# A change to a kernel

A Trainium2 kernel in raw Bass for eight cores. Each change is traced through the code before it is run; then its result is given, and at the end why.

## The inputs

From the reference program:

~~~python
D_MODEL = 1024
BATCH = 8
SEQ = 2048
DEPTH = 1
DEC_BATCH = 128
DEC_SEQ = 1
PAST_LEN = 16384
D_MIX = 2 * D_MODEL
SSD_WIDTH = (3 * D_MIX) // 4
SSD_HEAD_DIM = 64
SSD_HEADS = SSD_WIDTH // SSD_HEAD_DIM
SSD_GROUPS = 4
SSD_HEADS_PER_GROUP = SSD_HEADS // SSD_GROUPS
SSD_STATE = 64
SSD_CONV_W = 4
SSD_CHUNK = 128
CONV_DIM = SSD_WIDTH + 2 * SSD_GROUPS * SSD_STATE
POOL_WIDTH = D_MIX - SSD_WIDTH
POOL_WINDOWS = (2, 4, 8, 16)
POOL_GROUPS = len(POOL_WINDOWS)
POOL_GROUP_DIM = POOL_WIDTH // POOL_GROUPS
POOL_MAX = max(POOL_WINDOWS)
D_FF = 128 * ((8 * D_MODEL // 3 + 127) // 128)
FFN_CONV_W = 3
IN_COLS = SSD_WIDTH + CONV_DIM + SSD_HEADS + POOL_WIDTH
EPS = 1e-6
def setup_inputs(seed: int = 0) -> dict:
    key = jax.random.key(seed)
    ks = jax.random.split(key, 24)
    f32 = jnp.float32
    L = DEPTH
    def nrm(k, shape, scale):
        return jax.random.normal(k, shape, f32) * scale
    dt0 = jnp.exp(jax.random.uniform(ks[10], (L, SSD_HEADS), f32, math.log(1e-3), math.log(1e-1)))
    return {
        "x_prompt": nrm(ks[0], (BATCH, SEQ, D_MODEL), 1.0),
        "x_sample": nrm(ks[1], (DEC_BATCH, DEC_SEQ, D_MODEL), 1.0),
        "state_ssm": nrm(ks[2], (L, DEC_BATCH, SSD_HEADS, SSD_HEAD_DIM, SSD_STATE), 0.1),
        "state_conv": nrm(ks[3], (L, DEC_BATCH, SSD_CONV_W - 1, CONV_DIM), 1.0),
        "state_pool": nrm(ks[4], (L, DEC_BATCH, POOL_MAX - 1, POOL_WIDTH), 1.0),
        "state_ffn_conv": nrm(ks[5], (L, DEC_BATCH, FFN_CONV_W - 1, 2 * D_FF), 1.0),
        "norm1_w": 1.0 + nrm(ks[6], (L, D_MODEL), 0.02),
        "w_in": nrm(ks[7], (L, D_MODEL, IN_COLS), D_MODEL ** -0.5),
        "conv_w": nrm(ks[8], (L, SSD_CONV_W, CONV_DIM), SSD_CONV_W ** -0.5),
        "conv_b": nrm(ks[9], (L, CONV_DIM), 0.02),
        "dt_bias": dt0 + jnp.log(-jnp.expm1(-dt0)),
        "a_log": jnp.log(jax.random.uniform(ks[11], (L, SSD_HEADS), f32, 1.0, 16.0)),
        "d_skip": 1.0 + nrm(ks[12], (L, SSD_HEADS), 0.1),
        "ssd_norm_w": 1.0 + nrm(ks[13], (L, SSD_WIDTH), 0.02),
        "pool_w": nrm(ks[14], (L, POOL_GROUPS, POOL_GROUP_DIM, POOL_GROUP_DIM), POOL_GROUP_DIM ** -0.5),
        "pool_scale": 1.0 + nrm(ks[15], (L, POOL_WIDTH), 0.1),
        "w_out": nrm(ks[16], (L, D_MIX, D_MODEL), D_MIX ** -0.5),
        "norm2_w": 1.0 + nrm(ks[17], (L, D_MODEL), 0.02),
        "w_up": nrm(ks[18], (L, D_MODEL, 2 * D_FF), D_MODEL ** -0.5),
        "ffn_conv_w": nrm(ks[19], (L, FFN_CONV_W, 2 * D_FF), FFN_CONV_W ** -0.5),
        "ffn_conv_b": nrm(ks[20], (L, 2 * D_FF), 0.02),
        "w_down": nrm(ks[21], (L, D_FF, D_MODEL), D_FF ** -0.5),
        "final_norm_w": 1.0 + nrm(ks[22], (D_MODEL,), 0.02),
    }
~~~

## The kernel

This version passes the check below. Parts that the changes do not touch are left out, as marked.

~~~python
import contextlib
import numpy as np
import concourse.bass as bass
import concourse.mybir as mybir
from concourse.bass_utils import run_bass_kernel_spmd
F32 = mybir.dt.float32
BF16 = mybir.dt.bfloat16
AF = mybir.ActivationFunctionType
ALU = mybir.AluOpType
AX = mybir.AxisListType
NCORES = 8
D = 1024
SEQ = 2048
NS = 16
H = 24
P = 64
NST = 64
G = 4
SSDW = 1536
CONVD = 2048
POOLW = 512
DFF = 2816
INC = 4120
EPS = 1e-6
T1 = 256
T2 = 512
NT1 = SEQ // T1
NT2 = SEQ // T2
NEGBIG = -30000.0
class Signal:
    def __init__(self, nc, stack, name, table, step=1):
        self.sem = stack.enter_context(nc.semaphore(name))
        self.table = table.setdefault(name, {})
        self.step = step
        self.count = 0
    def did(self, *event):
        self.count += self.step
        self.table[event] = self.count
        return self.sem, self.step
    def after(self, *event):
        return self.sem, self.table.get(event, 1)
    def total(self):
        return self.sem, max(self.table.values(), default=1)
def bc(ap, shape):
    return ap.to_broadcast(list(shape))
def build_pass(table):
    nc = bass.Bass("TRN2", target_bir_lowering=False)
    def dram(name, shape, kind, dt=F32):
        return nc.dram_tensor(name, list(shape), dt, kind=kind).ap()
    EI, EO = "ExternalInput", "ExternalOutput"
# ... lines 51 to 90 left out
    def signal(name, step=1):
        return Signal(nc, st, name, table, step)
    def sb(stack, name, shape, dt=F32):
        return stack.enter_context(nc.sbuf_tensor(name, list(shape), dt))
    ps = st.enter_context(nc.psum_tensor("ps", [128, 8, 512], F32))
# ... lines 96 to 113 left out
    def cw(k, c):
        return vecA[:, 16 + k * 16 + c:17 + k * 16 + c]
    def cb(c):
        return vecA[:, 80 + c:81 + c]
    def fw(k, c):
        return vecB[:, k * 44 + c:k * 44 + c + 1]
    def fb(c):
        return vecB[:, 132 + c:133 + c]
    const_made = signal("const_made")
    const_dve = signal("const_dve")
# ... lines 124 to 183 left out
    y_st = [signal(f"y_st{j}", 16) for j in range(2)]
    f_norm_act = signal("f_norm_act")
    f_hn_tr = signal("f_hn_tr")
    f_hn_dve = signal("f_hn_dve")
    up_mm = signal("up_mm")
    up_act = signal("up_act")
    up_dve = signal("up_dve")
    up_pool = signal("up_pool")
    dn_mm = signal("dn_mm")
    dn_act = signal("dn_act")
    dn_dve = signal("dn_dve")
    stf_ld = signal("stf_ld", 16)
# ... lines 196 to 198 left out
    smp_up_act = signal("smp_up_act")
# ... lines 200 to 208 left out
    WA = sb(ws, "WA", [128, 8 * INC + 16 * D], BF16)
# ... lines 210 to 249 left out
    PC = 16
    NIT = 3 * (P // PC)
# ... lines 252 to 258 left out
    with nc.Block() as block:
# ... lines 260 to 354 left out
        def _(e):
            def rstd(col, n, rows, ev):
                e.activation(col, col, AF.Ln, scale=1.0 / n, bias=eps_t[0:rows, :]).then_inc(*smp_act.did(ev, "ln"))
                e.wait_ge(*smp_act.after(ev, "ln"))
                e.activation(col, col, AF.Exp, scale=-0.5).then_inc(*smp_act.did(ev, "rstd"))
            e.wait_ge(*bc_in.total())
            e.activation(a_bc[:], a_bc[:], AF.Exp).then_inc(*const_act.did("a"))
            e.wait_ge(*xs_in_ld.after("norm"))
            e.activation(junk[0:NS, :], xs_in[:], AF.Square, accum_out=ssq[0:NS, 2:3]).then_inc(*smp_act.did("sq"))
            e.wait_ge(*const_dve.after("eps"))
            e.wait_ge(*smp_act.after("sq"))
            rstd(ssq[0:NS, 2:3], D, NS, "norm")
            e.wait_ge(*smp_act.after("norm", "rstd"))
# ... lines 368 to 401 left out
            for g in range(4):
                if g:
                    e.wait_ge(*smp_act.after("ysq", g - 1))
                e.activation(junk[0:NS, 0:384], y_tok[:, g * 384:(g + 1) * 384], AF.Square,
                             accum_out=ssq4[0:NS, g:g + 1]).then_inc(*smp_act.did("ysq", g))
            e.wait_ge(*smp_act.after("ysq", 3))
            rstd(ssq4[0:NS, :], 384, NS, "y")
# ... lines 409 to 413 left out
        def _(e):
# ... lines 415 to 438 left out
            def bcw(k):
                return bc(cw3[:, k, :].unsqueeze(2), [128, 16, NS])
            e.wait_ge(*smp_act.after("Rs"))
            e.tensor_tensor(accs[:], Rs[:], bcw(3), ALU.mult).then_inc(*smp_dve.did("acc", 3))
# ... lines 443 to 505 left out
        def _(e):
# ... lines 507 to 544 left out
            for which, src in (("tok_raw", Rs), ("tok_xbc", xa_s)):
                if which == "tok_xbc":
                    e.wait_ge(*smp_act.after("xa"))
                for q4 in range(4):
                    if (which, q4) not in (("tok_raw", 0), ("tok_raw", 1)):
                        e.wait_ge(*smp_act.after("tok_raw" if which == "tok_raw" or q4 < 2 else "tok_xbc", (q4 - 2) % 4))
                    for q in range(4):
                        t = e.transpose(ps[0:NS, q4 % 2, q * 128:(q + 1) * 128], src[:, q4 * 4 + q, :], ident[:])
# ... lines 553 to 602 left out
    V = sb(pst, "V", [128, 4, 15 + T1])
    SA = [sb(pst, f"SA{g}", [128, 15 + T1]) for g in range(4)]
    SB = [None] + [sb(pst, f"SB{g}", [128, 15 + T1]) for g in range(1, 4)]
# ... lines 606 to 625 left out
    L = 15 + T1
    CBANK = (3, 4, 7)
    SUMS = []
    WIN = []
# ... lines 630 to 638 left out
    LASTSUM = [0, 2, 5, 9]
    HB = 8
    def b3(v):
        return bc(v.unsqueeze(2), [128, H, P])
    def chunks():
        return [(ti, j) for ti in range(NT1) for j in range(2)]
    with nc.Block() as block:
        def mixer_out(e, ti):
            for j in range(2):
                tok0 = ti * T1 + j * 128
                if ti:
                    e.wait_ge(*x2_st[j].after(ti - 1))
                e.dma_start(out=xres[j][:], in_=x_p[tok0:tok0 + 128, :]).then_inc(*xres_ld[j].did(ti))
                e.wait_ge(*res_dve.after(ti, j, 1))
                e.dma_start(out=x2s[tok0:tok0 + 128, :], in_=xres[j][:]).then_inc(*x2_st[j].did(ti))
        def pool_sum(e, ti, n):
            g, step, lo, src, dst = SUMS[n]
            e.wait_ge(*v_copy.after(ti, g))
            if step > 1:
                e.wait_ge(*win_pool.after(ti, "sum", n - 1))
            elif ti:
                e.wait_ge(*win_pool.after(ti, "shift", g))
            e.tensor_tensor(dst[:, lo:L], src[:, lo:L], src[:, lo - step:L - step],
                            ALU.add).then_inc(*win_pool.did(ti, "sum", n))
        def norm_tile(e, ti):
            for j in range(2):
                sq = ssq[:, j:j + 1]
                if j:
                    e.wait_ge(*norm_act.after(ti, 0, "xn"))
                e.wait_ge(*xin_ld[j].after(ti))
                e.activation(junk[:], xin[j][:], AF.Square, accum_out=sq).then_inc(*norm_act.did(ti, j, "sq"))
                e.wait_ge(*norm_act.after(ti, j, "sq"))
                e.activation(sq, sq, AF.Ln, scale=1.0 / D, bias=eps_t[:]).then_inc(*norm_act.did(ti, j, "ln"))
                e.wait_ge(*norm_act.after(ti, j, "ln"))
                e.activation(sq, sq, AF.Exp, scale=-0.5).then_inc(*norm_act.did(ti, j, "rstd"))
                e.wait_ge(*norm_act.after(ti, j, "rstd"))
                e.activation(xin[j][:], xin[j][:], AF.Copy, scale=sq).then_inc(*norm_act.did(ti, j, "xn"))
        def chan_silu(e, ti, c):
            accp = ps[:, CBANK[c % 3], 0:T1]
            e.wait_ge(*conv_dve.after(ti, c, 2))
            if c < 14:
                if c >= 4:
                    e.wait_ge(*chan_tr.after(ti, c - 4))
                elif ti:
                    e.wait_ge(*chan_tr.after(ti - 1, 12 + c if c < 2 else 8 + c))
                    if c < 2:
# ... lines 685 to 690 left out
        def chan_tok(e, ti, c):
            if c < 12 and c % 2 == 0:
                e.wait_ge(*chan_tr.after(ti, c))
                if ti:
                    e.wait_ge(*ssd_pool.after(ti - 1, 1, "xw"))
                e.activation(x_tok[:, :, c * 128:(c + 1) * 128],
                             ps[:, 5 + c % 2, 0:T1].rearrange("p (j t) -> p j t", j=2),
                             AF.Copy).then_inc(*chan_act.did(ti, c, "tok"))
        def act_chunk(e, ti, j):
            tsl = slice(j * 128, (j + 1) * 128)
            last = ti == NT1 - 1 and j == 1
            e.wait_ge(*ssd_dve.after(ti, j, "dend"))
            e.activation(cdec, ps[:, 6, 32:32 + H], AF.Exp).then_inc(*ssd_act.did(ti, j, "cdec"))
# ... lines 704 to 706 left out
            e.activation(eacum, acum, AF.Exp).then_inc(*ssd_act.did(ti, j, "eacum"))
            if j == 0 and ti + 1 < NT1:
                norm_tile(e, ti + 1)
            e.wait_ge(*ssd_mm.after(ti, j, "z", 2))
# ... lines 711 to 720 left out
            for g in range(2):
                if g:
                    e.wait_ge(*y_act.after(ti, j, "sq", 0))
                e.activation(junk[:, 0:384], ybuf[:, g * 384:(g + 1) * 384], AF.Square,
                             accum_out=ssq4[:, g:g + 1]).then_inc(*y_act.did(ti, j, "sq", g))
            e.wait_ge(*y_dve.after(ti, j, "sq", 3))
            e.wait_ge(*y_act.after(ti, j, "sq", 1))
            e.activation(ssq4[:], ssq4[:], AF.Ln, scale=1.0 / 384, bias=eps_t[:]).then_inc(*y_act.did(ti, j, "ln"))
            e.wait_ge(*y_act.after(ti, j, "ln"))
# ... lines 730 to 741 left out
        def hn_evict(e, ti, banks):
            for j in range(2):
                for half in range(2):
                    e.wait_ge(*hn_tr.after(ti, j, half))
                    e.tensor_tensor(hnT[ti % 2][:, half * 4:half * 4 + 4, j * 128:(j + 1) * 128],
                                    ps[:, banks[half], :].rearrange("p (k t) -> p k t", k=4),
                                    bc(n1w[:, half * 4:half * 4 + 4].unsqueeze(2), [128, 4, 128]),
                                    ALU.mult).then_inc(*hn_dve.did(ti, j, half))
        def chan_evict(e, ti, c):
            src = ps[:, 5 + c % 2, 0:T1].rearrange("p (j t) -> p j t", j=2)
            if c < 12 and c % 2:
                e.wait_ge(*chan_tr.after(ti, c))
                if ti:
                    e.wait_ge(*ssd_pool.after(ti - 1, 1, "xw"))
                e.tensor_copy(x_tok[:, :, c * 128:(c + 1) * 128], src).then_inc(*chan_dve.did(ti, c))
            elif c >= 12:
                e.wait_ge(*chan_tr.after(ti, c))
                if ti == 0:
# ... lines 760 to 763 left out
        def residual(e, ti, j, banks):
            e.wait_ge(*xres_ld[j].after(ti))
            for hh in range(2):
                e.wait_ge(*out_mm.after(ti, j, hh))
                e.tensor_tensor(xres[j][:, hh * 512:(hh + 1) * 512], ps[:, banks[hh], :],
                                xres[j][:, hh * 512:(hh + 1) * 512], ALU.add).then_inc(*res_dve.did(ti, j, hh))
        def dve_chunk(e, ti, j):
# ... lines 771 to 790 left out
            for k in range(6):
                for h in range(4 * k, 4 * k + 4):
                    e.wait_ge(*ssd_act.after(ti, j, "E", h))
                    if k >= 2 and h == 4 * k:
                        e.wait_ge(*ssd_mm.after(ti, j, "ydiag", k - 2))
                    e.tensor_tensor(Mh[h % HB][:], Eh[h % HB][:], CBsb[:, h // 6, :],
# ... lines 797 to 802 left out
            for g in (2, 3):
                if g == 3:
                    e.wait_ge(*y_dve.after(ti, j, "sq", 2))
                e.scalar_tensor_tensor(junkB[:], ybuf[:, g * 384:(g + 1) * 384], 1.0, ybuf[:, g * 384:(g + 1) * 384],
                                       ALU.mult, ALU.mult, accum_out=ssq4[:, g:g + 1]).then_inc(*y_dve.did(ti, j, "sq", g))
            e.wait_ge(*y_act.after(ti, j, "rstd"))
            for g in (1, 3):
                e.tensor_scalar(ybuf[:, g * 384:(g + 1) * 384], ybuf[:, g * 384:(g + 1) * 384], ssq4[:, g:g + 1], None,
                                ALU.mult).then_inc(*y_dve.did(ti, j, "yn", g))
            if j == 0 and ti + 1 < NT1:
                hn_evict(e, ti + 1, (6, 7))
            if j == 1:
# ... lines 815 to 832 left out
        def hn_transpose(e, ti, banks):
            for j in range(2):
                e.wait_ge(*norm_act.after(ti, j, "xn"))
                for half in range(2):
                    if j:
                        e.wait_ge(*hn_dve.after(ti, 0, half))
                    for i in range(4):
                        kc = half * 4 + i
                        t = e.transpose(ps[:, banks[half], i * 128:(i + 1) * 128], xin[j][:, kc * 128:(kc + 1) * 128], ident[:])
                    t.then_inc(*hn_tr.did(ti, j, half))
        def chan_transpose(e, ti, c):
            if c < 2:
                e.wait_ge(*v_copy.after(ti, c + 2))
            else:
                e.wait_ge(*(chan_act.after(ti, c - 2, "tok") if c % 2 == 0 else chan_dve.after(ti, c - 2)))
            e.wait_ge(*chan_act.after(ti, c, "silu"))
            for jx in range(2):
                t = e.transpose(ps[:, 5 + c % 2, jx * 128:(jx + 1) * 128], xsT[c % 4][:, jx * 128:(jx + 1) * 128], ident[:])
            t.then_inc(*chan_tr.did(ti, c))
        def out_proj(e, ti, j, banks):
            for hh in range(2):
                for kc in range(16):
                    m = e.matmul(ps[:, banks[hh], :], ycatT[:, kc, j * 128:(j + 1) * 128],
                                 w_out_sb[:, kc, hh * 512:(hh + 1) * 512], start=kc == 0, stop=kc == 15)
                m.then_inc(*out_mm.did(ti, j, hh))
        def pe_chunk(e, ti, j):
            hT = hnT[ti % 2]
            tsl = slice(j * 128, (j + 1) * 128)
            first = ti == 0 and j == 0
            e.wait_ge(*ssd_dve.after(ti, j, "dtA"))
            e.wait_ge(*(win_act.after(ti, 3) if j == 0 else ssd_dve.after(ti, 0, "state", 0)))
# ... lines 864 to 870 left out
            for g3 in range(3):
                if j == 0 and g3 < 2 and ti:
                    e.wait_ge(*res_dve.after(ti - 1, 1, g3))
                elif j == 0 and g3 == 2:
                    e.wait_ge(*dt_dve.after(ti, 1))
                elif j == 1:
                    e.wait_ge(*y_dve.after(ti, 0, "gated"))
                for kc in range(8):
# ... lines 879 to 910 left out
            e.wait_ge(*ssd_act.after(ti, j, "E", 23))
            if j == 0 and ti + 1 < NT1:
                hn_transpose(e, ti + 1, (6, 7))
            if j == 1:
# ... lines 915 to 923 left out
            for jj in range(2):
                if j == 0 and ti + 1 < NT1:
                    e.wait_ge(*hn_dve.after(ti + 1, 1, jj))
                elif j == 1:
                    e.wait_ge(*res_dve.after(ti, 0, jj))
                for a in range(2):
# ... lines 930 to 936 left out
        def decay_mm(e, ti, j, k):
            if k == 0:
                e.wait_ge(*ssd_act.after(ti, j, "cdec"))
                e.wait_ge(*ssd_dve.after(ti, j, "dtA_lo"))
            elif k == 1:
                e.wait_ge(*ssd_act.after(ti, j, "cb"))
            else:
                e.wait_ge(*ssd_act.after(ti, j, "E", 4 * (k - 2) + 3))
            for h in range(4 * k, 4 * k + 4):
                A = ps[:, 6 + k % 2, (h % 4) * 128:(h % 4 + 1) * 128]
# ... lines 947 to 950 left out
        def ydiag_mm(e, ti, j, k):
            for h in range(4 * k, 4 * k + 4):
                col = h * 64
                yo = ps[:, col // 512, col % 512:col % 512 + 64]
                e.wait_ge(*ssd_dve.after(ti, j, "M", h))
                e.matmul(yo, Mh[h % HB][:], x_tok[:, j, col:col + 64], start=False, stop=False, skip_group_check=True)
                m = e.matmul(yo, Dmat[:, h, :], x_tok[:, j, col:col + 64], start=False, stop=h % 8 == 7, skip_group_check=True)
            m.then_inc(*ssd_mm.did(ti, j, "ydiag", k))
# ... lines 959 to 985 left out
        def _(e):
# ... lines 987 to 993 left out
            for ti in range(NT1):
# ... lines 995 to 1000 left out
                for c in range(16):
                    R = Rst[c % 2]
                    if ti or c >= 2:
                        e.wait_ge(*conv_dve.after(*((ti, c - 2) if c >= 2 else (ti - 1, c + 14)), 2))
                        e.wait_ge(*conv_pool.after(*((ti, c - 2) if c >= 2 else (ti - 1, c + 14)), "save"))
                    e.tensor_copy(R[:, 0:3], halo[:, c, :]).then_inc(*conv_pool.did(ti, c, "load"))
                    e.wait_ge(*conv_act.after(ti, c, "raw"))
                    e.wait_ge(*conv_pool.after(ti, c, "load"))
                    e.tensor_copy(halo[:, c, :], R[:, T1:T1 + 3]).then_inc(*conv_pool.did(ti, c, "save"))
                    if todo:
                        pool_sum(e, ti, todo.pop(0))
# ... lines 1012 to 1027 left out
        def _(e):
            norm_tile(e, 0)
            for ti in range(NT1):
# ... lines 1031 to 1046 left out
                for c in range(16):
                    R = Rst[c % 2]
                    accp = ps[:, CBANK[c % 3], 0:T1]
                    e.wait_ge(*proj_mm.after(ti, "xbc", c))
                    if ti or c >= 2:
                        e.wait_ge(*conv_dve.after(*((ti, c - 2) if c >= 2 else (ti - 1, c + 14)), 2))
                        e.wait_ge(*conv_pool.after(*((ti, c - 2) if c >= 2 else (ti - 1, c + 14)), "save"))
                    e.activation(R[:, 3:3 + T1], accp, AF.Copy).then_inc(*conv_act.did(ti, c, "raw"))
                    e.activation(accp, accp, AF.Identity, scale=cw(3, c), bias=cb(c)).then_inc(*conv_act.did(ti, c, "tap"))
# ... lines 1056 to 1079 left out
        def _(e):
# ... lines 1081 to 1083 left out
            for ti in range(NT1):
# ... lines 1085 to 1088 left out
                for c in range(16):
                    R = Rst[c % 2]
# ... lines 1091 to 1122 left out
        def _(e):
            hn_transpose(e, 0, (0, 1))
            for ti in range(NT1):
# ... lines 1126 to 1134 left out
                for c in range(4):
                    col = 3608 + c * 128
                    if c >= 2:
                        e.wait_ge(*v_copy.after(ti, c - 2))
                    elif ti:
                        e.wait_ge(*(y_dve.after(ti - 1, 1, "ycat", 2) if c == 0 else ssd_dve.after(ti - 1, 1, "state", 0)))
                    for kc in range(8):
# ... lines 1142 to 1144 left out
                for c in range(16):
                    col = SSDW + c * 128
                    if c >= 3:
                        e.wait_ge(*(chan_act.after(ti, c - 3, "silu")))
                    elif ti:
                        e.wait_ge(*(y_dve.after(ti - 1, 1, "ycat", 0), y_act.after(ti - 1, 1, "ycat", 3),
                                    ssd_dve.after(ti - 1, 1, "state", 1))[c])
                    for kc in range(8):
                        m = e.matmul(ps[:, CBANK[c % 3], 0:T1], w_in_sb[:, kc, col:col + 128], hT[:, kc, :],
                                     start=kc == 0, stop=kc == 7)
                    m.then_inc(*proj_mm.did(ti, "xbc", c))
                    if c >= 2:
                        chan_transpose(e, ti, c - 2)
                e.wait_ge(*win_dve.after(ti))
                for g in range(4):
                    e.wait_ge(*chan_dve.after(ti, 12 + g // 2))
                    e.matmul(ps[:, 5 + g // 2, (g % 2) * T1:(g % 2 + 1) * T1], pw16[:, g, :],
                             mT16[:, g, :]).then_inc(*pool_mm.did(ti, g))
                for j in range(2):
                    pe_chunk(e, ti, j)
            for q in range(4):
                if q < 2:
                    e.wait_ge(*ssd_dve.after(NT1 - 1, 1, "state", q))
                else:
                    e.wait_ge(*tail_act.after("conv", q - 2))
                e.wait_ge(*conv_pool.total())
                for i in range(4):
                    t = e.transpose(ps[0:3, 6 + q % 2, i * 128:(i + 1) * 128], halo[:, q * 4 + i, :], ident[:])
                t.then_inc(*tail_pe.did("conv", q))
            e.wait_ge(*tail_act.after("conv", 2))
            for i in range(4):
                t = e.transpose(ps[0:15, 6, i * 128:(i + 1) * 128], V[:, i, T1:T1 + 15], ident[:])
            t.then_inc(*tail_pe.did("pool"))
            for q in range(6):
                e.wait_ge(*(res_dve.after(NT1 - 1, 1, q) if q < 2 else tail_act.after("state", q - 2)))
                e.transpose(ps[:, q % 2, 0:128], H32[:, q * 128:(q + 1) * 128], ident[:]).then_inc(*tail_pe.did("state", q))
    pst.close()
    ws.close()
    fst = contextlib.ExitStack()
    w_up_sb = sb(fst, "w_up_sb", [128, 8, 2 * DFF], BF16)
    w_dn_sb = sb(fst, "w_dn_sb", [128, 22, D], BF16)
    w_up_v = w_up.rearrange("(k p) c -> p k c", p=128)
    halo2 = sb(fst, "halo2", [128, 44, 2])
    ssq2 = sb(fst, "ssq2", [128, 8])
    hn2T = sb(fst, "hn2T", [128, 8, T2], BF16)
    hnS = sb(fst, "hnS", [128, 8, NS], BF16)
    R = sb(fst, "R", [128, 4, 2 + T2])
    A = sb(fst, "A", [128, 4, T2])
    actT = sb(fst, "actT", [128, 22, T2], BF16)
    actS = sb(fst, "actS", [128, 22, NS], BF16)
    xb = sb(fst, "xb", [128, 2, D])
    xr = sb(fst, "xr", [128, 2, D])
    uraw = sb(fst, "uraw", [128, 44 * NS])
    junk2 = sb(fst, "junk2", [128, D], BF16)
    stf_in = xr[:].rearrange("p a b -> p (a b)")[:, 0:11 * 128].rearrange("p (q c) -> p q c", q=11)
    stfT = xb[:].rearrange("p a b -> p (a b)")[:, 0:44 * NS * 2]
    stfV = stfT.rearrange("p (c b k) -> p c b k", c=44, b=NS)
    Aflat = A[:].rearrange("p a b -> p (a b)")
    SW = 22 * NS
    accS = [Aflat[:, 0:SW], Aflat[:, SW:2 * SW]]
    tmpS = Aflat[:, 2 * SW:3 * SW]
    rows_s = Aflat[:, 3 * SW:3 * SW + 768].rearrange("p (i c) -> p i c", i=6)
    rows_p = Aflat[:, 3 * SW + 768:3 * SW + 896]
    UPB = []
    for g4 in range(6):
        lo, hi = 4 * g4, min(22, 4 * g4 + 4)
        UPB += [(lo, hi), (22 + lo, 22 + hi)]
    up_block = {cc: b for b, (lo, hi) in enumerate(UPB) for cc in range(lo, hi)}
    LAST = NT2 - 1
    SJ = 4
    def norm_blocks(t):
        return [(j, 128) for j in range(4)] + ([(SJ, NS)] if t == LAST else [])
    def Rt(half, fc):
        return R[:, 2 * half + fc % 2, :]
    def At(half, fc):
        return A[:, 2 * half + fc % 2, :]
    def dn_bank(j):
        return 6 if j % 2 == 0 else 4
    def c3(v):
        return v.rearrange("p (c b) -> p c b", c=22)
    with nc.Block() as block:
        def load_rows(e, t, j):
            n = 128 if j < SJ else NS
            if j >= 2:
                e.wait_ge(*f_hn_tr.after(t, j - 2, 1))
            elif t:
                e.wait_ge(*f_hn_tr.after(t - 1, j + 2, 1))
            r0 = t * T2 + j * 128
            e.dma_start(out=xb[0:n, j % 2, :], in_=x2s[r0:r0 + n, :]).then_inc(*xb_ld[j % 2].did(t, j))
        def load_residual(e, t, j):
            n = 128 if j < SJ else NS
            if j >= 2:
                e.wait_ge(*y_st[j % 2].after(t, j - 2))
            elif t == LAST:
                e.wait_ge(*stf_tr.after(10))
            elif t:
                e.wait_ge(*y_st[j].after(t - 1, j + 2))
            r0 = t * T2 + j * 128
            e.dma_start(out=xr[0:n, j % 2, :], in_=x2s[r0:r0 + n, :]).then_inc(*xr_ld[j % 2].did(t, j))
        def store_rows(e, t, j):
            n = 128 if j < SJ else NS
            r0 = t * T2 + j * 128
            e.wait_ge(*dn_dve.after(t, j, "y"))
            e.dma_start(out=y_p[r0:r0 + n, :] if j < SJ else y_s, in_=xr[0:n, j % 2, :]).then_inc(*y_st[j % 2].did(t, j))
        def norm_rows(e, t, j, n):
            x, sq = xb[0:n, j % 2, :], ssq2[0:n, j:j + 1]
            e.wait_ge(*xb_ld[j % 2].after(t, j))
            e.activation(junk2[0:n, :], x, AF.Square, accum_out=sq).then_inc(*f_norm_act.did(t, j, "sq"))
            e.wait_ge(*f_norm_act.after(t, j, "sq"))
            e.activation(sq, sq, AF.Ln, scale=1.0 / D, bias=eps_t[0:n, :]).then_inc(*f_norm_act.did(t, j, "ln"))
            e.wait_ge(*f_norm_act.after(t, j, "ln"))
            e.activation(sq, sq, AF.Exp, scale=-0.5).then_inc(*f_norm_act.did(t, j, "rstd"))
            e.wait_ge(*f_norm_act.after(t, j, "rstd"))
            e.activation(x, x, AF.Copy, scale=sq).then_inc(*f_norm_act.did(t, j, "xn"))
        def final_rstd(e, t, j):
            n = 128 if j < SJ else NS
            sq = ssq2[0:n, 5 + j % 2:6 + j % 2]
            e.wait_ge(*dn_dve.after(t, j, "add", 1))
            e.activation(junk2[0:n, :], xr[0:n, j % 2, :], AF.Square, accum_out=sq).then_inc(*dn_act.did(t, j, "sq"))
            e.wait_ge(*dn_act.after(t, j, "sq"))
            e.activation(sq, sq, AF.Ln, scale=1.0 / D, bias=eps_t[0:n, :]).then_inc(*dn_act.did(t, j, "ln"))
            e.wait_ge(*dn_act.after(t, j, "ln"))
            e.activation(sq, sq, AF.Exp, scale=-0.5).then_inc(*dn_act.did(t, j, "rstd"))
        def gate_silu(e, t, fc):
            e.wait_ge(*up_dve.after(t, fc, 0, 1))
            e.activation(At(0, fc), At(0, fc), AF.Silu).then_inc(*up_act.did(t, fc, "silu"))
        def gate_mult(e, t, fc):
            e.wait_ge(*up_act.after(t, fc, "silu"))
            e.wait_ge(*up_dve.after(t, fc, 1, 1))
            e.tensor_tensor(actT[:, fc, :], At(0, fc), At(1, fc), ALU.mult).then_inc(*up_dve.did(t, fc, "act"))
        def tap(e, t, fc, half, k):
            cc = 22 * half + fc
            if k == 0:
                e.wait_ge(*up_act.after(t, fc, half, "tap"))
                e.wait_ge(*up_pool.after(t, fc, half, "load"))
            else:
                e.wait_ge(*up_dve.after(t, fc, half, 0))
            e.scalar_tensor_tensor(At(half, fc), Rt(half, fc)[:, k:k + T2], fw(k, cc), At(half, fc),
                                   ALU.mult, ALU.add).then_inc(*up_dve.did(t, fc, half, k))
        def hn_evict2(e, t, j, n):
            dst = hn2T[:, :, j * 128:j * 128 + n] if j < SJ else hnS[:]
            for half in range(2):
                e.wait_ge(*f_hn_tr.after(t, j, half))
                e.tensor_tensor(dst[:, half * 4:half * 4 + 4, :],
                                ps[:, 2 * (j % 2) + half, 0:4 * n].rearrange("p (k t) -> p k t", k=4),
                                bc(n2w[:, half * 4:half * 4 + 4].unsqueeze(2), [128, 4, n]),
                                ALU.mult).then_inc(*f_hn_dve.did(t, j, half))
        def residual_rows(e, t, j):
            n = 128 if j < SJ else NS
            e.wait_ge(*xr_ld[j % 2].after(t, j))
            for hh in range(2):
                e.wait_ge(*dn_mm.after(t, j, hh))
                e.tensor_tensor(xr[0:n, j % 2, hh * 512:(hh + 1) * 512], ps[0:n, dn_bank(j) + hh, :],
                                xr[0:n, j % 2, hh * 512:(hh + 1) * 512], ALU.add).then_inc(*dn_dve.did(t, j, "add", hh))
        def final_rows(e, t, j):
            n = 128 if j < SJ else NS
            e.wait_ge(*dn_act.after(t, j, "rstd"))
            e.scalar_tensor_tensor(xr[0:n, j % 2, :], xr[0:n, j % 2, :], ssq2[0:n, 5 + j % 2:6 + j % 2], fnw_bc[0:n, :],
                                   ALU.mult, ALU.mult).then_inc(*dn_dve.did(t, j, "y"))
        def hn_transpose2(e, t, j, n):
            e.wait_ge(*f_norm_act.after(t, j, "xn"))
            for half in range(2):
                b = 2 * (j % 2) + half
                if j >= 2:
                    e.wait_ge(*f_hn_dve.after(t, j - 2, half))
                elif t:
                    e.wait_ge(*up_act.after(t - 1, 20 + half, j, "tap"))
                for q in range(4):
                    kc = half * 4 + q
                    tr = e.transpose(ps[:, b, q * n:(q + 1) * n], xb[0:n, j % 2, kc * 128:(kc + 1) * 128], ident[0:n, 0:n])
                tr.then_inc(*f_hn_tr.did(t, j, half))
        def down(e, t, j):
            n = 128 if j < SJ else NS
            for hh in range(2):
                b = dn_bank(j) + hh
                if j >= 2:
                    e.wait_ge(*dn_dve.after(t, j - 2, "add", hh))
                elif t == LAST and j == 1:
                    e.wait_ge(*smp_up_dve.after(hh, "tap", 2))
                elif t and t < LAST:
                    e.wait_ge(*dn_dve.after(t - 1, j + 2, "add", hh))
                if j == SJ:
                    e.wait_ge(*smp_up_dve.after("act"))
                for fc in range(22):
                    if j == 0 and hh == 0 and fc >= 16:
                        e.wait_ge(*up_dve.after(t, fc, "act"))
                    m = e.matmul(ps[0:n, b, :], actT[:, fc, j * 128:j * 128 + n] if j < SJ else actS[:, fc, :],
                                 w_dn_sb[:, fc, hh * 512:(hh + 1) * 512], start=fc == 0, stop=fc == 21)
                m.then_inc(*dn_mm.did(t, j, hh))
        @block.sync
        def _(e):
            for j in range(4):
                load_rows(e, 0, j)
            for t in range(NT2):
                if t < LAST:
                    load_rows(e, t + 1, 0)
                    load_rows(e, t + 1, 1)
# ... lines 1342 to 1345 left out
                        e.dma_start(out=stf_in[c * 32:(c + 1) * 32],
                                    in_=st_ffn.rearrange("b k (q c p) -> c (b k) q p", c=4, p=128)[c]).then_inc(*stf_ld.did(c))
                load_residual(e, t, 0)
                load_residual(e, t, 1)
                for j in range(4):
                    if t < LAST and j + 2 < len(norm_blocks(t + 1)):
                        load_rows(e, t + 1, j + 2)
                    store_rows(e, t, j)
                    if j < 2 or (t == LAST and j == 2):
                        load_residual(e, t, j + 2)
                if t == LAST:
                    e.wait_ge(*row_act.after("s", 1))
                    for i in range(6):
                        n = min(8, 44 - 8 * i)
                        e.dma_start(out=ffn_s[:, 1, i * 1024:i * 1024 + n * 128].rearrange("b (c p) -> c b p", c=n),
                                    in_=rows_s[0:n * NS, i, :]).then_inc(*row_st.did(i))
                    e.wait_ge(*row_act.after("p"))
                    e.dma_start(out=ffn_p.rearrange("k (c p) -> c k p", c=44), in_=rows_p[0:88, :]).then_inc(*row_st.did("p"))
                    store_rows(e, t, SJ)
            e.wait_ge(*row_st.total())
            e.wait_ge(*ffn_old_st.total())
            for j in range(2):
                e.wait_ge(*y_st[j].total())
        @block.gpsimd
        def _(e):
            e.memset(halo2[:], 0.0).then_inc(*halo2_made.did())
            for b, (lo, hi) in enumerate(UPB):
                e.dma_start(out=w_up_sb[:, :, lo * 128:hi * 128],
                            in_=w_up_v[:, :, lo * 128:hi * 128]).then_inc(*w_up_in[b].did())
            for fc in range(22):
                e.dma_start(out=w_dn_sb[:, fc, :], in_=w_down[fc * 128:(fc + 1) * 128, :]).then_inc(*w_dn_in.did(fc))
            e.wait_ge(*halo2_made.after())
            for t in range(NT2):
                for fc in range(22):
                    for half in range(2):
                        cc = 22 * half + fc
                        if fc >= 2:
                            e.wait_ge(*up_dve.after(t, fc - 2, half, 1))
                            e.wait_ge(*up_pool.after(t, fc - 2, half, "save"))
                        elif t:
                            e.wait_ge(*up_dve.after(t - 1, 20 + fc, half, 1))
                        if t:
                            e.wait_ge(*up_pool.after(t - 1, fc, half, "save"))
                        e.tensor_copy(Rt(half, fc)[:, 0:2], halo2[:, cc, :]).then_inc(*up_pool.did(t, fc, half, "load"))
                        e.wait_ge(*up_act.after(t, fc, half, "raw"))
                        e.wait_ge(*up_pool.after(t, fc, half, "load"))
                        e.tensor_copy(halo2[:, cc, :], Rt(half, fc)[:, T2:T2 + 2]).then_inc(*up_pool.did(t, fc, half, "save"))
        @block.scalar
        def _(e):
            for j in range(4):
                norm_rows(e, 0, j, 128)
            for t in range(NT2):
                for fc in range(22):
                    for half in range(2):
                        cc = 22 * half + fc
                        accp = ps[:, 2 * half + fc % 2, :]
                        e.wait_ge(*up_mm.after(t, fc, half))
                        if fc >= 2 or t:
                            before = (t, fc - 2) if fc >= 2 else (t - 1, 20 + fc)
                            e.wait_ge(*up_pool.after(*before, half, "save"))
                            e.wait_ge(*up_dve.after(*before, "act"))
                        e.activation(Rt(half, fc)[:, 2:2 + T2], accp, AF.Copy).then_inc(*up_act.did(t, fc, half, "raw"))
                        e.activation(At(half, fc), accp, AF.Identity, scale=fw(2, cc),
                                     bias=fb(cc)).then_inc(*up_act.did(t, fc, half, "tap"))
                    if fc:
                        gate_silu(e, t, fc - 1)
                gate_silu(e, t, 21)
                if t < LAST:
                    norm_rows(e, t + 1, 0, 128)
                    for j in range(4):
                        if j < 3:
                            norm_rows(e, t + 1, j + 1, 128)
                        elif t + 1 == LAST:
                            norm_rows(e, t + 1, SJ, NS)
                        final_rstd(e, t, j)
            for half in range(2):
                e.wait_ge(*smp_up_mm.after(half))
                e.activation(uraw[:, half * SW:(half + 1) * SW], ps[:, 4 + half, 0:SW], AF.Copy).then_inc(*smp_up_act.did(half))
            e.wait_ge(*smp_up_dve.after(0, "conv"))
            e.activation(accS[0], accS[0], AF.Silu).then_inc(*smp_up_act.did("silu"))
            final_rstd(e, LAST, 0)
            for b in range(2):
                e.wait_ge(*row_tr.after("s", b))
                w = 512 if b == 0 else 256
                e.activation(rows_s[:, 4 * b:4 * b + w // 128, :].rearrange("p i c -> p (i c)"), ps[:, b, 0:w],
                             AF.Copy).then_inc(*row_act.did("s", b))
            e.wait_ge(*row_tr.after("p"))
            e.activation(rows_p[0:88, :], ps[0:88, 2, 0:128], AF.Copy).then_inc(*row_act.did("p"))
            e.dma_start(out=ffn_s[:, 0, :], in_=st_ffn[:, 1, :]).then_inc(*ffn_old_st.did())
            for j in range(1, 5):
                final_rstd(e, LAST, j)
        @block.vector
        def _(e):
            for j in range(4):
                hn_evict2(e, 0, j, 128)
            for t in range(NT2):
                if t == LAST:
                    for i in range(3):
                        w = (512, 512, 384)[i]
                        e.wait_ge(*stf_tr.after((3, 7, 10)[i]))
                        e.tensor_copy(stfT[:, i * 512:i * 512 + w], ps[:, 4 + i, 0:w]).then_inc(*stf_dve.did(i))
                for fc in range(22):
                    tap(e, t, fc, 0, 0)
                    tap(e, t, fc, 1, 0)
                    tap(e, t, fc, 0, 1)
                    tap(e, t, fc, 1, 1)
                    if fc:
                        gate_mult(e, t, fc - 1)
                gate_mult(e, t, 21)
                if t < LAST:
                    for j in range(4):
                        residual_rows(e, t, j)
                        hn_evict2(e, t + 1, j, 128)
                        if j == 3 and t + 1 == LAST:
                            hn_evict2(e, t + 1, SJ, NS)
                        if j:
                            final_rows(e, t, j - 1)
                    final_rows(e, t, 3)
            e.wait_ge(*up_dve.after(LAST, 21, "act"))
            for half in range(2):
                def wb(k):
                    return bc(vecB[:, k * 44 + half * 22:k * 44 + half * 22 + 22].unsqueeze(2), [128, 22, NS])
                acc = c3(accS[half])
                e.wait_ge(*smp_up_act.after(half))
                e.tensor_tensor(acc, c3(ps[:, 4 + half, 0:SW]), wb(2), ALU.mult).then_inc(*smp_up_dve.did(half, "tap", 2))
                e.wait_ge(*smp_up_dve.after(half, "tap", 2))
                e.tensor_tensor(acc, acc, wb(3), ALU.add).then_inc(*smp_up_dve.did(half, "bias"))
                for k in range(2):
                    e.wait_ge(*smp_up_dve.after(half, "acc" if k else "bias"))
                    e.tensor_tensor(c3(tmpS), stfV[:, half * 22:(half + 1) * 22, :, k], wb(k),
                                    ALU.mult).then_inc(*smp_up_dve.did(half, "tap", k))
                    e.wait_ge(*smp_up_dve.after(half, "tap", k))
                    e.tensor_tensor(acc, acc, c3(tmpS), ALU.add).then_inc(*smp_up_dve.did(*((half, "acc") if k == 0 else (half, "conv"))))
            residual_rows(e, LAST, 0)
            e.wait_ge(*smp_up_act.after("silu"))
            e.wait_ge(*smp_up_dve.after(1, "conv"))
            e.tensor_tensor(actS[:].rearrange("p c b -> p (c b)"), accS[0], accS[1], ALU.mult).then_inc(*smp_up_dve.did("act"))
            for j in range(1, 5):
                residual_rows(e, LAST, j)
                final_rows(e, LAST, j - 1)
            final_rows(e, LAST, SJ)
        @block.tensor
        def _(e):
            for j in range(4):
                hn_transpose2(e, 0, j, 128)
            for t in range(NT2):
                if t == LAST:
                    e.wait_ge(*stf_ld.total())
                    for q in range(11):
# ... lines 1495 to 1500 left out
                for fc in range(22):
                    for half in range(2):
# ... lines 1503 to 1510 left out
                        m.then_inc(*up_mm.did(t, fc, half))
                    if t == LAST:
                        if fc == 0:
                            e.wait_ge(*stf_dve.total())
# ... lines 1515 to 1523 left out
                for j in range(4):
                    down(e, t, j)
                    if t < LAST:
                        hn_transpose2(e, t + 1, j, 128)
                        if j == 3 and t + 1 == LAST:
                            hn_transpose2(e, t + 1, SJ, NS)
                    elif j == 0:
                        e.wait_ge(*smp_up_act.after(1))
                        for i in range(6):
                            w = min(128, 44 * NS - i * 128)
                            tr = e.transpose(ps[0:w, i // 4, i % 4 * 128:(i % 4 + 1) * 128], uraw[:, i * 128:i * 128 + w], ident[:])
                            if i in (3, 5):
                                tr.then_inc(*row_tr.did("s", i // 4))
                        e.wait_ge(*up_pool.total())
                        e.transpose(ps[0:88, 2, 0:128], halo2[:].rearrange("p c k -> p (c k)"), ident[:]).then_inc(*row_tr.did("p"))
            down(e, LAST, SJ)
    fst.close()
    st.close()
    return nc
def build_nc():
    table = {}
    build_pass(table)
    return build_pass(table)
_NC_CACHE = {}
def kernel(x_prompt, x_sample, state_ssm, state_conv, state_pool, state_ffn_conv,
# ... lines 1549 to 1588 left out
    R = res.results
# ... lines 1590 to 1600 left out
    ffn_sample = cat("ffn_s")[None]
    return (y_prompt, y_sample, ssm_prompt, ssm_sample, conv_prompt, conv_sample,
            pool_prompt, pool_sample, ffn_prompt, ffn_sample)
~~~

## The check

Each version is built for the chip and then run in the instruction-level simulator with its race detector on. The run must end, and the outputs must be finite and agree with the reference within bounds. A version can fail by a data race, a semaphore race, a deadlock, NaN or inf, wrong values, a read of memory that it has not written, or a refusal by the build. The simulator fills memory that was never written with NaN and refuses most reads of bytes that still belong to an earlier tile.

## Change 1, to the kernel above

~~~diff
--- before.py
+++ after.py
@@ -1189,13 +1189,12 @@
     hn2T = sb(fst, "hn2T", [128, 8, T2], BF16)
     hnS = sb(fst, "hnS", [128, 8, NS], BF16)
     R = sb(fst, "R", [128, 4, 2 + T2])
-    A = sb(fst, "A", [128, 4, T2])
+    A = sb(fst, "A", [128, 6, T2])
     actT = sb(fst, "actT", [128, 22, T2], BF16)
     actS = sb(fst, "actS", [128, 22, NS], BF16)
     xb = sb(fst, "xb", [128, 2, D])
     xr = sb(fst, "xr", [128, 2, D])
-    uraw = sb(fst, "uraw", [128, 44 * NS])
-    junk2 = sb(fst, "junk2", [128, D], BF16)
+    junk2 = R[:, 1::2, 0:T2]
     stf_in = xr[:].rearrange("p a b -> p (a b)")[:, 0:11 * 128].rearrange("p (q c) -> p q c", q=11)
     stfT = xb[:].rearrange("p a b -> p (a b)")[:, 0:44 * NS * 2]
     stfV = stfT.rearrange("p (c b k) -> p c b k", c=44, b=NS)
@@ -1205,6 +1204,7 @@
     tmpS = Aflat[:, 2 * SW:3 * SW]
     rows_s = Aflat[:, 3 * SW:3 * SW + 768].rearrange("p (i c) -> p i c", i=6)
     rows_p = Aflat[:, 3 * SW + 768:3 * SW + 896]
+    uraw = Aflat[:, 3 * SW + 896:5 * SW + 896]
     UPB = []
     for g4 in range(6):
         lo, hi = 4 * g4, min(22, 4 * g4 + 4)
@@ -1217,7 +1217,7 @@
     def Rt(half, fc):
         return R[:, 2 * half + fc % 2, :]
     def At(half, fc):
-        return A[:, 2 * half + fc % 2, :]
+        return A[:, 3 * half + fc % 3, :]
     def dn_bank(j):
         return 6 if j % 2 == 0 else 4
     def c3(v):
@@ -1246,10 +1246,15 @@
             r0 = t * T2 + j * 128
             e.wait_ge(*dn_dve.after(t, j, "y"))
             e.dma_start(out=y_p[r0:r0 + n, :] if j < SJ else y_s, in_=xr[0:n, j % 2, :]).then_inc(*y_st[j % 2].did(t, j))
+        def halves(v):
+            return v.rearrange("p (a b) -> p a b", a=2)
         def norm_rows(e, t, j, n):
             x, sq = xb[0:n, j % 2, :], ssq2[0:n, j:j + 1]
             e.wait_ge(*xb_ld[j % 2].after(t, j))
-            e.activation(junk2[0:n, :], x, AF.Square, accum_out=sq).then_inc(*f_norm_act.did(t, j, "sq"))
+            if t and j == 0:
+                e.wait_ge(*up_pool.after(t - 1, 21, 1, "save"))
+                e.wait_ge(*up_dve.after(t - 1, 21, 1, 1))
+            e.activation(junk2[0:n], halves(x), AF.Square, accum_out=sq).then_inc(*f_norm_act.did(t, j, "sq"))
             e.wait_ge(*f_norm_act.after(t, j, "sq"))
             e.activation(sq, sq, AF.Ln, scale=1.0 / D, bias=eps_t[0:n, :]).then_inc(*f_norm_act.did(t, j, "ln"))
             e.wait_ge(*f_norm_act.after(t, j, "ln"))
@@ -1260,7 +1265,9 @@
             n = 128 if j < SJ else NS
             sq = ssq2[0:n, 5 + j % 2:6 + j % 2]
             e.wait_ge(*dn_dve.after(t, j, "add", 1))
-            e.activation(junk2[0:n, :], xr[0:n, j % 2, :], AF.Square, accum_out=sq).then_inc(*dn_act.did(t, j, "sq"))
+            if t == LAST and j == 0:
+                e.wait_ge(*up_pool.after(t, 21, 1, "save"))
+            e.activation(junk2[0:n], halves(xr[0:n, j % 2, :]), AF.Square, accum_out=sq).then_inc(*dn_act.did(t, j, "sq"))
             e.wait_ge(*dn_act.after(t, j, "sq"))
             e.activation(sq, sq, AF.Ln, scale=1.0 / D, bias=eps_t[0:n, :]).then_inc(*dn_act.did(t, j, "ln"))
             e.wait_ge(*dn_act.after(t, j, "ln"))
@@ -1384,6 +1391,10 @@
                             e.wait_ge(*up_pool.after(t, fc - 2, half, "save"))
                         elif t:
                             e.wait_ge(*up_dve.after(t - 1, 20 + fc, half, 1))
+                            if fc == 1:
+                                e.wait_ge(*dn_act.after(t - 1, 3, "sq"))
+                        elif fc == 1:
+                            e.wait_ge(*f_norm_act.after(0, 3, "sq"))
                         if t:
                             e.wait_ge(*up_pool.after(t - 1, fc, half, "save"))
                         e.tensor_copy(Rt(half, fc)[:, 0:2], halo2[:, cc, :]).then_inc(*up_pool.did(t, fc, half, "load"))
@@ -1403,7 +1414,9 @@
                         if fc >= 2 or t:
                             before = (t, fc - 2) if fc >= 2 else (t - 1, 20 + fc)
                             e.wait_ge(*up_pool.after(*before, half, "save"))
-                            e.wait_ge(*up_dve.after(*before, "act"))
+                            e.wait_ge(*up_dve.after(*before, half, 1))
+                            if fc >= 3 or t:
+                                e.wait_ge(*up_dve.after(*((t, fc - 3) if fc >= 3 else (t - 1, 19 + fc)), "act"))
                         e.activation(Rt(half, fc)[:, 2:2 + T2], accp, AF.Copy).then_inc(*up_act.did(t, fc, half, "raw"))
                         e.activation(At(half, fc), accp, AF.Identity, scale=fw(2, cc),
                                      bias=fb(cc)).then_inc(*up_act.did(t, fc, half, "tap"))
@@ -1418,6 +1431,7 @@
                         elif t + 1 == LAST:
                             norm_rows(e, t + 1, SJ, NS)
                         final_rstd(e, t, j)
+            e.wait_ge(*up_dve.after(LAST, 21, "act"))
             for half in range(2):
                 e.wait_ge(*smp_up_mm.after(half))
                 e.activation(uraw[:, half * SW:(half + 1) * SW], ps[:, 4 + half, 0:SW], AF.Copy).then_inc(*smp_up_act.did(half))
@@ -1446,11 +1460,12 @@
                         e.tensor_copy(stfT[:, i * 512:i * 512 + w], ps[:, 4 + i, 0:w]).then_inc(*stf_dve.did(i))
                 for fc in range(22):
                     tap(e, t, fc, 0, 0)
+                    if fc >= 2:
+                        gate_mult(e, t, fc - 2)
                     tap(e, t, fc, 1, 0)
                     tap(e, t, fc, 0, 1)
                     tap(e, t, fc, 1, 1)
-                    if fc:
-                        gate_mult(e, t, fc - 1)
+                gate_mult(e, t, 20)
                 gate_mult(e, t, 21)
                 if t < LAST:
                     for j in range(4):
~~~

### Trace

**1. Hunks in order.**
- `A` grows to `[128, 6, T2]`. `uraw` and `junk2` lose their tensors, and `junk2 = R[:, 1::2, 0:T2]` (slots 1 and 3 of `R`).
- `uraw` becomes `Aflat` columns 1952 to 2656.
- `At` becomes `A[:, 3 * half + fc % 3, :]`.
- `norm_rows` and `final_rstd` write 3-D junk through `halves`. The first gains two waits (j == 0, t > 0), the second one wait (LAST, j == 0).
- Pool at fc == 1 waits for the last Square.
- ACT replaces the `act` wait of fc-2 by the tap wait of fc-2 plus `act` of fc-3.
- ACT waits for `up_dve(LAST, 21, "act")` before `uraw`.
- DVE moves `gate_mult` to fc-2, after `tap(e, t, fc, 0, 0)`.

**2. Space and operands.** Per partition, `A` adds 2·512·4 = 4096 bytes. Removed are 704·4 = 2816 and 1024·2 = 2048, so the net is 768 bytes less. Junk is now fp32 with shape [n, 2, 512], and the input `halves(x)` is [n, 2, 512] too. Partitions still come from dim 0 and later dims step inside the row: slot step 2·514 elements, highest element 3·514+511, inside 2056. `junk2[0:n]` indexes only the first dim, as `stf_in[c * 32:(c + 1) * 32]` does. Does `accum_out` still sum all 1024 values? The Trainium skill's activation-table page says the accumulator adds the fp32 results along the free dim, and both free dims form one stream per instruction. How the builder folds a 3-D free shape is not printed; nothing shown restricts it to 2-D.

**3. Junk against R at the start.** `norm_rows(0, 0..3)` writes slots 1 and 3, columns 0 to 511. Pool's t=0, fc=0 load goes to slots 0 and 2, untouched. At fc=1 the branch `elif fc == 1` takes `f_norm_act.after(0, 3, "sq")`, for each half, before writing `[:, 0:2]` of slots 1 and 3. ACT's own raw write into slot 1 comes after its wait on each "sq", since "ln" waits for it. Successive junk writes are separated by the same waits.

**4. Junk between tiles.** Last users of the odd slots in tile t are fc=21: taps read columns 0 to 512, and save reads 512 and 513. `norm_rows(t+1, 0)` waits for `up_pool(t, 21, 1, "save")` and `up_dve(t, 21, 1, 1)`. On DVE the half-0 taps of fc=21 precede `tap(21, 1, 1)`, so the count includes them; fc=19 is earlier still. Rows j=1 to 3 and SJ follow on ACT. Every `final_rstd(t, j)` with t < LAST also follows `norm_rows(t+1, 0)`.

On the other side, Pool at t+1, fc=1 waits for `dn_act.after(t, 3, "sq")`. ACT's order is norm 0, then (norm j+1 or SJ, final j) for j=0 to 3, so `final_rstd(t, 3)` is its last junk write. Nothing is left between it and the load.

**5. Junk in the last tile.** `final_rstd(LAST, 0)` comes after ACT's new wait on `up_dve(LAST, 21, "act")`, which follows every tap, and adds `up_pool(LAST, 21, 1, "save")`. No later tile writes `R`.

**6. Rt reuse inside a tile.** ACT raw at fc writes `Rt[:, 2:514]`, slot fc%2, last read by fc-2 taps and save. Both are waited for, per half: `up_dve(*before, half, 1)` and `up_pool(*before, half, "save")`. Example t=0, fc=2, half 1: taps (0, 1, 1) and save (0, 1). For t>0, fc=0 gives 20 and fc=1 gives 21, matching slot parity.

**7. At with three slots.** t=0: fc 0, 1, 2 take fresh slots 0, 1, 2, with no `act` wait needed. fc=3 returns to slot 0 and waits for act 0; fc=12 takes slot 0 and waits for act 9; fc=21 takes slot 0 and waits for act 18.

Across tiles, 22 is not a multiple of 3: t, fc=0 writes slot 0, last used by fc=21 of t-1, but the new line waits for only act 19. Is act 21 ordered? `final_rstd(t-1, 0)` on ACT waits for `dn_dve(t-1, 0, "add", 1)`; that add waits for `dn_mm(t-1, 0, 1)`; the `down` matmuls with j=0, hh=0 wait for `up_dve(t, fc, "act")` through fc=21. So semaphores carry act 21 to ACT before tile t starts, and the mismatch is harmless.

**8. DVE order and deadlock.** At fc DVE runs tap(fc,0,0), gate_mult(fc-2), tap(fc,1,0), tap(fc,0,1), tap(fc,1,1). ACT at the start of fc waits for act fc-3, which stands after tap(fc-1,0,0). That needs ACT tap fc-1 (issued) and Pool load fc-1, whose needs are taps and saves of fc-3. It also needs silu fc-3, issued at the end of ACT's trip fc-2. At fc=3: act 0 needs tap(2,0,0) and silu 0, both reachable.

`gate_silu(fc-1)` at the end of trip fc needs tap(fc-1,0,1). In front of it on DVE stand gate_mult(fc-3), whose silu is issued, and tap(fc-1,1,0), whose ACT tap is issued.

End: tap(21,0,1) stands behind gate_mult(19), with silu 19 issued in trip 20. Then gate_mult 20 uses silu 20 from trip 21, and gate_mult 21 uses the trailing `gate_silu(t, 21)`. Trips 0 to 19 are covered by fc=2 to 21. No cycle. Pool's fc=1 wait on `dn_act(t-1, 3, "sq")` depends on PE `down` and DVE adds of t-1, none of which needs Pool's tile t.

**9. PE reading actT early.** `down` waits for act only for fc >= 16. Do fc 0 to 15 still reach PE finished, now that ACT trails by three? The matmul for fc=21 reuses the bank of fc=19, so it needs ACT's reads of fc=19; its wait lies in left-out lines. ACT's fc=19 instructions now wait for act 16 (formerly 17), whose count includes acts 0 to 15 earlier on DVE. The threshold 16 still fits, by a margin reduced by one, if that unseen wait is the bank's. Writes to `actT` in tile t+1 come after `residual_rows(t, 3)`, which waits for `dn_mm(t, 3, 1)`.

**10. uraw in Aflat.** Width 6·512 = 3072. accS 0–704, tmpS 704–1056, rows_s 1056–1824, rows_p 1824–1952, uraw 1952–2656: disjoint. uraw overlays old slots 3 to 5, the half-1 tiles, read last by gate_mult 20 and 21. ACT's `e.wait_ge(*up_dve.after(LAST, 21, "act"))` orders that; without it this would race. Readers are the PE transposes, after `smp_up_act.after(1)`; both halves are written by then, and the last transpose ends at 704. DVE's accS writes wait for the same act count themselves. The bank 4 and 5 read by DVE still waits for `smp_up_act(half)`, so ACT and VectorE do not meet there. The added ACT wait cannot cycle: DVE's taps and gate_mults need no sample work that ACT issues after it.

**11. Weighing.** No fault emerges. The riskiest new accesses are the junk overlay on slots 1 and 3 and the wrap of three slots over 22 trips. The overlay is closed by the norm_rows waits and Pool's `e.wait_ge(*dn_act.after(t - 1, 3, "sq"))`; the wrap by `down`'s act waits through `final_rstd`. What remains open is the 3-D `accum_out` form and the left-out PE wait. The forecast is that the version passes.

Verdict before the run: it passes the check (chance of passing: 88 in 100).

### Result

The version passed the check. It also gave the right result on a Trainium2 chip.

## Why change 1 passed

A near version failed with a data race:

~~~text
RaceCondition: Single-core race (core 0)
WRITE(A) without proper synchronization with prior op WRITE(A) which is DVE instruction #1880, but this WRITE is only synchronized with DVE instructions through #1879.
Prior Instruction I-18282 : DVE TensorScalarPtr out=[dt.float32@A_set+1536:[[3072, 128], [1, 512]]] in=[dt.float32@R_set+1543:[[2056, 128], [1, 512]], dt.float32@vecB_set+87:[[176, 128], [1, 1]], dt.float32@A_set+1536:[[3072, 128], [1, 512]]] op0=AluOpType.mult reverse0=False op1=AluOpType.add reverse1=False apply_transpose=False is_tensor_scalar_addr=False is_scalar_tensor_tensor=True is_tensor_tensor_scan=False negate_second_output=False  update:S[up_dve]++1
[cut]
~~~

From that version to this one:

~~~diff
--- before.py
+++ after.py
@@ -1432,4 +1432,5 @@
                             norm_rows(e, t + 1, SJ, NS)
                         final_rstd(e, t, j)
+            e.wait_ge(*up_dve.after(LAST, 21, "act"))
             for half in range(2):
                 e.wait_ge(*smp_up_mm.after(half))
~~~

The near version breaks where `uraw` moves into `A`. It covers `Aflat` columns 1952 to 2656, inside slots 3 to 5 (1536 to 3072), which are now the half-1 tiles of `At`. ACT's copies into `uraw` must therefore follow the last DVE accesses of those slots. `e.wait_ge(*up_dve.after(LAST, 21, "act"))`, placed before the copies, orders them: DVE issues every tap and `gate_mult` of the tile no later than that count.

The near version differs only by that line. Its message names the prior write: output `A_set+1536` is slot 3, input `R_set+1543` is 3·514+1, and `vecB_set+87` is 44+43. That is tap 1 of channel 43, so `tap(e, t, 21, 1, 1)`. The later writer is not named in the part shown. Of the two copies only the half-0 one, into columns 1952 to 2304, overlaps slot 3, at 1952 to 2048. ACT's other late writes in slot 3, `rows_s` and `rows_p`, come after `row_tr` waits, and PE's `down(e, t, j)` before those transposes has waited for act 21. Coverage "through #1879" fits ACT's last earlier wait on `up_dve`, in `gate_silu(e, t, 21)`, for `up_dve.after(t, 21, 0, 1)`: the tap issued just before. `smp_up_mm` did not supply the order.

The rule, from the message: two engines' writes to the same bytes need a semaphore path covering the earlier write. The near version on a chip: not run.

The trace in hindsight. The forecast was right. Step 10 decided it: it overlaid `uraw` on slots 3 to 5, quoted the ACT wait and said "without it this would race", as the near version shows.

False in step 10: "read last by gate_mult 20 and 21". Slot 3 is read last by `gate_mult` 21, slot 4 by 19 and slot 5 by 20; the same wait covers all three.

Step 9 rested on a PE wait in left-out lines, and step 2 left the 3-D `accum_out` form open. The passing run and the right result on the chip settle that the builder takes that form and that the sums come out right. They also show no early read of `actT`, without showing the unseen line.

To carry over. When a scratch buffer is moved onto storage that another engine wrote and read earlier, find that engine's last access to the overlapped columns and check that the new writer itself waits for a count that covers it.
